# A change to a kernel

A Trainium2 kernel in raw Bass. Each change is traced through the code before it is run; then its result is given, and at the end why.

## The inputs

From the reference program:

~~~python
D_MODEL = 1024
BATCH = 1
SEQ = 256
DEPTH = 2
N_A = DEPTH // 2
N_B = DEPTH - N_A
CONV_W = 3
D_FF = 2816
N_HEADS = 16
N_KV_GROUPS = 4
HPG = N_HEADS // N_KV_GROUPS
HEAD_DIM = 64
CMP_LEN = 32
CMP_STRIDE = 16
CMP_HIDDEN = 128
SLC_LEN = 64
N_SEL = 16
WINDOW = 512
Q_BLOCK = 128
BAND = WINDOW + Q_BLOCK
N_BUCKETS = 32
MAX_DISTANCE = 128
N_KV_SLOTS = 6
EPS = 1e-6
NEG = -1e30
kernel_name = 'yoco_shortconv_nsa_hybrid'
_drawn_inputs = setup_inputs
def setup_inputs(seed: int = 0) -> dict:
    key = jax.random.key(seed)
    k = jax.random.split(key, 20)
    def nrm(kk, shape, scale):
        return jax.random.normal(kk, shape, jnp.float32) * scale
    def gain(kk, shape):
        return 1.0 + 0.02 * jax.random.normal(kk, shape, jnp.float32)
    d, f, hd = D_MODEL, D_FF, N_HEADS * HEAD_DIM
    return {
        'x': nrm(k[0], (BATCH, SEQ, d), 1.0),
        'mix_norm': gain(k[1], (DEPTH, d)),
        'a_w_in': nrm(k[2], (N_A, d, 3 * d), d ** -0.5),
        'a_conv': nrm(k[3], (N_A, CONV_W, d), CONV_W ** -0.5),
        'a_w_out': nrm(k[4], (N_A, d, d), d ** -0.5),
        'ffn_norm': gain(k[5], (DEPTH, d)),
        'ffn_up': nrm(k[6], (DEPTH, d, 2 * f), d ** -0.5),
        'ffn_conv': nrm(k[7], (DEPTH, CONV_W, 2 * f), CONV_W ** -0.5),
        'ffn_down': nrm(k[8], (DEPTH, f, d), f ** -0.5),
        'kv_norm': gain(k[9], (d,)),
        'w_kv': nrm(k[10], (d, N_KV_SLOTS * N_KV_GROUPS * HEAD_DIM), d ** -0.5),
        'cmp_pe': nrm(k[11], (2, CMP_LEN, HEAD_DIM), 0.1),
        'cmp_w1': nrm(k[12], (2, CMP_LEN * HEAD_DIM, CMP_HIDDEN), (CMP_LEN * HEAD_DIM) ** -0.5),
        'cmp_b1': nrm(k[13], (2, CMP_HIDDEN), 0.02),
        'cmp_w2': nrm(k[14], (2, CMP_HIDDEN, HEAD_DIM), CMP_HIDDEN ** -0.5),
        'b_w_qg': nrm(k[15], (N_B, d, hd + 3 * N_HEADS), d ** -0.5),
        'b_w_o': nrm(k[16], (N_B, hd, d), hd ** -0.5),
        'rel_bias': nrm(k[17], (N_BUCKETS, N_HEADS), 0.5),
        'final_norm': gain(k[18], (d,)),
    }
def setup_inputs(seed=0):
    import zlib
    import numpy as np
    out = dict(_drawn_inputs(seed))
    spreads = {}
    factors = {'ffn_norm': 3.358, 'kv_norm': 8.0, 'cmp_pe': 11.04, 'cmp_b1': 47.85, 'final_norm': 8.418}
    for name, (base, spread) in spreads.items():
        noise = np.random.default_rng([zlib.crc32(name.encode()), seed]).standard_normal(out[name].shape)
        drawn = base * np.exp(spread * noise) if base else spread * noise
        out[name] = jnp.asarray(drawn.astype(out[name].dtype))
    for name, factor in factors.items():
        out[name] = (out[name] * factor).astype(out[name].dtype)
    return out
~~~

## The kernel

This version passes the check below. Parts that the changes do not touch are left out, as marked.

~~~python
import math
from contextlib import ExitStack
import numpy as np
import concourse.bass as bass
from concourse import mybir
ALU = mybir.AluOpType
ACT = mybir.ActivationFunctionType
F32 = mybir.dt.float32
F32R = mybir.dt.float32r
P = 128
D = 1024
T = 256
KT = D // P
F = 2816
FU = F // P
AU = D // P
HEADS = 16
GROUPS = 4
HPG = HEADS // GROUPS
HD = 64
CL, CS = 32, 16
NC = (T - CL) // CS + 1
BUCKETS = 32
MAXD = 128
EPS = 1e-6
NEG = -1e30
PW = 1024
PAR = {}
_at = 0
for _name, _n in (("gains", 6 * KT), ("a_taps", 3 * AU), ("f_taps", 2 * 2 * FU * 3), ("pe", 2 * 16),
                  ("b1", 2), ("w2", 2 * HD)):
    PAR[_name] = _at
    _at += _n
NPAR = _at
GAIN = {"mix0": 0, "ffn0": 1, "kv": 2, "mix1": 3, "ffn1": 4, "final": 5}
B_ORDER = ([("cmp", t) for t in range(4)] + [("key", t) for t in range(4)] + [("val", t) for t in range(4)]
           + [("w1", 0), ("gate", 0), ("w1", 1), ("q", 0), ("w1", 2), ("w1", 3), ("q", 1)] + [("q", t) for t in range(2, 8)]
           + [("o", t) for t in range(8)])
NB = len(B_ORDER)
UP_SLOTS, DOWN_SLOTS = 6, 3
AHEAD = 6
WARM = 18
KEEP_WARM = 5
O_FIRST = B_ORDER.index(("o", 0))
Q_BEFORE = 4
Q_RING = 6
def q_index(t):
    return B_ORDER.index(("q", t))
# ... lines 49 to 65 left out
            turns[slot] = turns.get(slot, 0) + 1
            table[key] = dict(n=n, slot=slot, turn=turns[slot], prev=used.get(slot))
            used[slot] = n
    return table
def bucket_of(dist):
    half = BUCKETS // 2
    if dist < half:
        return dist
    large = half + int(np.float32(np.log(np.float32(dist) / np.float32(half))) / np.float32(math.log(MAXD / half))
                       * np.float32(BUCKETS - half))
    return min(large, BUCKETS - 1)
def one_hot_of_distances():
    hot = np.zeros((BUCKETS + 1, 512), np.float32)
    for m in range(511):
        hot[bucket_of(255 - m) if m <= 255 else BUCKETS, m] = 1.0
    return hot
def build(nc, xT, xt, par, final, hot, rel, a_up, a_down, f_up, f_down, b_up, b_down, scratch, out):
    piece = plan_pieces()
    ctx = ExitStack()
    with ctx:
        def sb(name, shape, dt=F32):
            return ctx.enter_context(nc.sbuf_tensor(name, shape, dt))
        def sem(name):
            return ctx.enter_context(nc.semaphore(name))
        x = sb("x", [P, 2, D])
        gx = sb("gx", [P, KT, 2 * T], F32R)
        gx_hi, gx_lo = (gx[:, :, n * T:(n + 1) * T] for n in range(2))
        gq_hi = sb("gq_hi", [P, KT, T], F32R)
        gq_lo = sb("gq_lo", [P, KT, T], F32R)
        w_hi = sb("w_hi", [P, UP_SLOTS + DOWN_SLOTS, PW], F32R)
        w_lo = sb("w_lo", [P, UP_SLOTS + DOWN_SLOTS, PW], F32R)
        staged = sb("staged", [P, UP_SLOTS + 1, PW])
        bias = sb("bias", [P, HEADS, T])
        x_first = bias[:, 0:KT, :]
        y = sb("y", [P, 2, 16 * 4 * NC], F32R)
        y_hi, y_lo = y[:, 0, :], y[:, 1, :]
        params = sb("params", [P, NPAR])
        rstd = sb("rstd", [P, T])
        sums = sb("sums", [P, 6])
        ones = sb("ones", [P, P])
        ident = sb("ident", [P, P])
        eps = sb("eps", [P, 1])
        vc = sb("vc", [2 * 32, 2, 2 * HD])
        WORK = 8736
        work = sb("work", [P, WORK])
        def part(at, n, rows=P):
            return work[0:rows, at:at + n]
        shifted = part(0, 3 * 2 * 258).rearrange("p (r c t) -> p r c t", r=3, c=2)
        conv = part(1548, 3 * 2 * T).rearrange("p (r c t) -> p r c t", r=3, c=2)
        squares = part(3084, 1024)
        xn = part(4400, 2 * D).rearrange("p (t a b n) -> p t a b n", t=2, a=2, b=4)
        x_parts = x[:].rearrange("p t (a b n) -> p t a b n", a=2, b=4)
        final_row = part(6448, D)
        hot_sb = part(4400, 512, BUCKETS + 1)
        table_sb = part(5424, HEADS, BUCKETS + 1)
        rows_sb = part(5440, 384, HEADS)
        rstd2 = part(5840, T)
        tokens = part(0, 2048).rearrange("p (j g t) -> p j g t", j=2, g=GROUPS)
        block_in = part(2048, 16 * 4 * NC)
        gelu = part(3008, 5 * 120).rearrange("p (k n) -> p k n", k=5)
        gateT = part(3616, T, 3 * HEADS)
        HW = 3 * T
        ends_soft = part(0, 2 * 4 * 32).rearrange("p (r k h n) -> p r k h n", r=2, k=2, h=2)
        soft = part(256, 4 * HW).rearrange("p (r n) -> p r n", r=4)
        P0 = 256 + 4 * HW
        probsT = part(P0, 2 * HW).rearrange("p (r n) -> p r n", r=2)
        ends_T = part(P0 + 2 * HW, T, 2 * 32)
        Q0 = P0 + 2 * HW + T
        qT = part(Q0, Q_RING * T).rearrange("p (i t) -> p i t", i=Q_RING)
        K0 = Q0 + Q_RING * T
        keysT = part(K0, 2 * (NC + 2 * T)).rearrange("p (a n) -> p a n", a=2)
        V0 = K0 + 2 * (NC + 2 * T)
        vals = part(V0, 2 * 512).rearrange("p (k n) -> p k n", k=2)
        assert V0 + 1024 <= WORK
        def stats_of(e, a, b):
            return stats[:, e // 2 % 2, e % 2, a:b]
        def ends_of(i):
            return ends_soft[:, i % 2, :, :, 0:NC]
        def over_ends(ap):
            return ap.rearrange("p h k -> p k h").unsqueeze(3).to_broadcast([P, 2, 2, NC])
        def span(e, n):
            at, w = SPANS[n]
            return soft[:, e % 4, at:at + w]
        stats = sb("stats", [P, 2, 2, 18])
        ends_bias = sb("ends_bias", [P, HEADS, 2, NC])
        ends_max = sb("ends_max", [P, 2, 2, 2])
        gate = sb("gate", [P, 2, 3 * HEADS])
        rowmask = sb("rowmask", [P, 1])
        rstd_t = sb("rstd_t", [P, 4])
        tiny = sb("tiny", [P, 12])
        psum = ctx.enter_context(nc.psum_tensor("bank", [P, 8, 512], F32))
        bank = [psum[:, i, :] for i in range(8)]
        landed = [sem(f"landed{s}") for s in range(UP_SLOTS + 1)]
        x_landed = [sem(f"x_landed{b}") for b in range(4)]
        par_landed, hot_landed, bias_landed = sem("par_landed"), sem("hot_landed"), sem("bias_landed")
        hi_up, lo_up, used_up = sem("hi_up"), sem("lo_up"), sem("used_up")
        hi_down, lo_down, used_down = sem("hi_down"), sem("lo_down"), sem("used_down")
        scaled, tapped, convolved, silued, y_done, y_hi_done, y_lo_done = (
            {s: sem(f"{n}_{s}") for s in ("a", "f0", "f1")}
            for n in ("scaled", "tapped", "convolved", "silued", "y_done", "y_hi_done", "y_lo_done"))
        acc_done, x_new = sem("acc_done"), sem("x_new")
        gx_hi_done, gx_lo_done = sem("gx_hi_done"), sem("gx_lo_done")
        gq_hi_done, gq_lo_done = sem("gq_hi_done"), sem("gq_lo_done")
        x_td_landed, final_landed = sem("x_td_landed"), sem("final_landed")
        squared, halved, deviated, rstd_done = sem("squared"), sem("halved"), sem("deviated"), sem("rstd_done")
        rstd_spread, rstd_ready, xn_done, xn_far, x_turned = (
            sem(n) for n in ("rstd_spread", "rstd_ready", "xn_done", "xn_far", "x_turned"))
        lo_read = {s: sem(f"lo_read_{s}") for s in ("f0", "f1")}
        padded = sem("padded")
# ... lines 175 to 186 left out
        turned0, turned1, probs0, probs1 = sem("turned0"), sem("turned1"), sem("probs0"), sem("probs1")
        headed, o_hi_done, o_lo_done = sem("headed"), sem("o_hi_done"), sem("o_lo_done")
        zeroed = sem("zeroed")
        out_done, stored = sem("out_done"), sem("stored")
        NORM = {"a": 0, "f0": 1, "b": 2, "f1": 3, "end": 4}
        GAIN_OF = {"a": "mix0", "f0": "ffn0", "b": "kv", "f1": "ffn1"}
        LAST_PIECE = {"f0": (used_down, piece[("a", "down", AU - 1, 0)]["n"]), "b": (used_down, piece[("f0", "down", FU - 1, 0)]["n"]),
                      "f1": (used_up, piece[("b", "up", NB - 1, 0)]["n"]), "end": (used_down, piece[("f1", "down", FU - 1, 0)]["n"])}
        def looped(i):
            return not isinstance(i, int)
        ROUNDS = 3
        PER = {"a": 2, "f0": 6, "f1": 6}
        def gain(name, kt):
            at = PAR["gains"] + GAIN[name] * KT + kt
            return params[:, at:at + 1]
        def tap(st, c, i, k, which):
            if st == "a":
                at = PAR["a_taps"] + 3 * k + which + 3 * PER[st] * i
            else:
                at = PAR["f_taps"] + 3 * ((int(st[1]) * 2 + c) * FU + k) + which + 3 * PER[st] * i
            return params[:, bass.ds(at, 1)]
        def piece_of(st, kind, k, c):
            return piece[(st, kind, k, c)]
        def before(q, st, kind):
            if st[0] == "f" and kind == "down":
                return max(-1 if q["prev"] is None else q["prev"], q["n"] - DOWN_SLOTS)
            return q["prev"]
        def stride(st, kind):
            return {"a": {"up": 6, "down": 2}}.get(st, {"up": 12, "down": 6})[kind]
        blocks = [y[:], gx[:].rearrange("p k m -> p (k m)").rearrange("p (n m) -> p n m", n=2)[:, :, 0:16 * 4 * NC]]
        hidden = [bank[6], bank[3]]
        def pair_bank(b):
            return bank[b // 2 % 3][:, b % 2 * T:(b % 2 + 1) * T]
        ACC = {"a": 4, "f0": 0, "b": 0, "f1": 4}
        UP = {"a": 0, "f0": 4, "f1": 0}
        TURNED = {"f0": 0, "b": 4, "f1": 4}
        ACC_BEFORE = {"f0": ACC["a"], "b": ACC["f0"], "f1": ACC["b"], "end": ACC["f1"]}
        def pair_of(st, k, n):
            at = UP[st] + 2 * (k % 2)
            return psum[:, at:at + 2, n * T:(n + 1) * T]
        def turned_x(st, kt):
            return bank[TURNED[st] + kt % 4][:, kt // 4 * T:(kt // 4 + 1) * T]
        def q_bank(t):
            return bank[{0: 1, 1: 0, 2: 2}.get(t, 7)][:, 0:T]
        block = ctx.enter_context(nc.Block())
        @block.sync
        def _(sp):
# ... lines 234 to 252 left out
            def ups(st, k, i=0):
                for c in range(3 if st == "a" else 2):
                    load(st, "up", k, c, i)
            def b_pieces(first, last):
                for b in range(first, last):
                    load("b", "up", b, 0)
            def x_tiles(b):
                sp.dma_start(x_first[:, 2 * b:2 * b + 2, :], xT[:, 2 * b:2 * b + 2, :]).then_inc(x_landed[b], 16)
# ... lines 261 to 283 left out
            for st in ("f0", "f1"):
# ... lines 285 to 298 left out
                if st == "f0":
                    b_pieces(6, NB)
                    ups("f1", 0)
                    ups("f1", 1)
            sp.wait_ge(headed, HEADS // 2)
            sp.dma_start(final_row, final).then_inc(final_landed, 16)
            for b in range(4):
# ... lines 306 to 308 left out
            sp.wait_ge(stored, 64)
        @block.gpsimd
        def _(pool):
            nc.gpsimd.memset(ones[:], 1.0).then_inc(consts_done, 1)
            nc.gpsimd.memset(ident[:], 0.0).then_inc(consts_done, 1)
            nc.gpsimd.memset(eps[:], EPS).then_inc(consts_done, 1)
            nc.gpsimd.memset(rowmask[:], 1.0).then_inc(consts_done, 1)
            pool.wait_ge(consts_done, 4)
            nc.gpsimd.affine_select(out=ident[:], in_=ident[:], compare_op=ALU.not_equal, fill=1.0, base=0,
                                    pattern=[[-1, P]], channel_multiplier=1).then_inc(consts_done, 1)
            nc.gpsimd.affine_select(out=rowmask[:], in_=rowmask[:], compare_op=ALU.is_ge, fill=0.0, base=P - CL,
                                    pattern=[[0, 1]], channel_multiplier=-1).then_inc(consts_done, 1)
            nc.gpsimd.memset(vc[:], 0.0).then_inc(consts_done, 1)
            def pads(n):
                nc.gpsimd.memset(shifted[:, :, :, 0:2], 0.0).then_inc(padded, 1)
            def rest(st, kind, k, c):
                q = piece_of(st, kind, k, c)
                hi, lo = (hi_up, lo_up) if kind == "up" else (hi_down, lo_down)
                pool.wait_ge(hi, q["n"] + 1)
                pool.wait_ge(lo, q["n"])
                nc.gpsimd.tensor_tensor(w_lo[:, q["slot"], :], staged[:, min(q["slot"], UP_SLOTS), :],
                                        w_hi[:, q["slot"], :].bitcast(F32), ALU.subtract).then_inc(lo, 1)
            pads(0)
            pool.wait_ge(rows_copied, 1)
            pool.dma_start(scratch, rows_sb).then_inc(rows_stored, 16)
            pool.wait_ge(rows_stored, 16)
            diagonals = bass.AP(tensor=scratch.tensor, offset=0, ap=[[1, P], [384, HEADS], [1, T]])
            pool.dma_start(bias[:], diagonals).then_inc(bias_landed, 16)
            nc.gpsimd.memset(ends_bias[:], NEG).then_inc(ends_ready, 1)
            pool.wait_ge(ends_ready, 1)
            pool.wait_ge(bias_landed, 16)
            nc.gpsimd.tensor_copy(ends_bias[:, :, 0, 0:NC0], bias[:, :, P + CL - 1::CS]).then_inc(ends_ready, 1)
            nc.gpsimd.tensor_copy(ends_bias[:, :, 1, :], bias[:, :, CL - 1::CS]).then_inc(ends_ready, 1)
            rest("a", "down", AU - 1, 0)
            rest("f0", "up", 1, 1)
            rest("f0", "down", FU - 1, 0)
            rest("b", "up", 3, 0)
            for j in range(2):
                pool.wait_ge(tokens_shifted, j + 1)
                if j:
                    pool.wait_ge(block_lo_done, 1)
                tok, pe_j = tokens[:, j, 0, 0:1], params[:, PAR["pe"] + 16 * j:PAR["pe"] + 16 * j + 16]
                tok = bass.AP(tensor=tok.tensor, offset=tok.offset, ap=[tok.ap[0], [2, 16], [T, GROUPS], [CS, NC]])
                pe_j = pe_j.unsqueeze(2).unsqueeze(3).to_broadcast([P, 16, GROUPS, NC])
                nc.gpsimd.tensor_tensor(block_in.rearrange("p (i g c) -> p i g c", i=16, g=GROUPS), tok, pe_j,
                                        ALU.add).then_inc(block_done, 1)
                pool.wait_ge(block_hi_done, j + 1)
                nc.gpsimd.tensor_tensor(blocks[j][:, 1, :], block_in, blocks[j][:, 0, :].bitcast(F32),
                                        ALU.subtract).then_inc(block_lo_done, 1)
            pool.wait_ge(block_lo_done, 2)
            for r in range(2):
                nc.gpsimd.memset(ends_soft[:, r, :, :, NC:32], 0.0).then_inc(zeroed, 1)
            def lower_ends(i):
                pool.wait_ge(ends_maxed, i + 1)
                nc.gpsimd.tensor_tensor(ends_of(i), ends_of(i), over_ends(ends_max[:, i % 2]), ALU.subtract).then_inc(ends_lowered, 1)
            def rest_half(b, h):
                q = piece_of("b", "up", b, 0)
                cols = slice(h * 512, h * 512 + 512)
                if h == 0:
                    pool.wait_ge(hi_up, q["n"] + 1)
                    pool.wait_ge(lo_up, q["n"])
                r = nc.gpsimd.tensor_tensor(w_lo[:, q["slot"], cols], staged[:, q["slot"], cols],
                                            w_hi[:, q["slot"], cols].bitcast(F32), ALU.subtract)
                if h:
                    r.then_inc(lo_up, 1)
            lower_ends(0)
            for e in range(HEADS):
                pool.wait_ge(weighted, e + 1)
                for n in NEAR:
                    q = nc.gpsimd.tensor_scalar(span(e, n), span(e, n), stats_of(e, 12 + n, 13 + n), None, ALU.mult)
                q.then_inc(normed, 1)
                if e % 2:
                    nc.gpsimd.tensor_tensor(ends_of(e // 2), ends_of(e // 2), over_ends(stats[:, e // 2 % 2, :, 12:14]),
                                            ALU.mult).then_inc(ends_weighted, 1)
                elif e + 2 < HEADS:
                    lower_ends(e // 2 + 1)
                if e in REST_AFTER:
                    rest_half(*REST_AFTER[e])
            pool.wait_ge(headed, HEADS // 2)
            pads(1)
            rest("f1", "up", 1, 1)
            rest("f1", "down", FU - 1, 0)
        @block.scalar
        def _(act):
            preloads = []
            def preload(func):
                n = len(preloads)
                preloads.append(func)
                nc.scalar.activation(tiny[:, n:n + 1], eps[:], func)
            act.wait_ge(consts_done, 3)
            preload(ACT.Copy)
            def lead(st, kind, k, c, i=0):
                q = piece_of(st, kind, k, c)
                move = stride(st, kind) * i
                s = min(q["slot"], UP_SLOTS)
# ... lines 404 to 413 left out
            def square(t, cols, at):
                nc.scalar.activation(squares[:, cols], x[:, t, cols], ACT.Square,
                                     accum_out=sums[:, at:at + 1]).then_inc(squared, 1)
# ... lines 417 to 440 left out
                def root(t):
                    act.wait_ge(squared, 4 * k - 2 + 2 * t + 2)
                    act.wait_ge(halved, 2 * (k - 1) + t + 1)
                    nc.scalar.activation(rstd_t[:, 2 + t:3 + t], sums[:, 2 * t + 1:2 * t + 2], ACT.Sqrt, bias=sums[:, 4 + t:5 + t],
                                         scale=1.0 / D).then_inc(deviated, 1)
# ... lines 446 to 522 left out
            UB = piece[("b", "up", 0, 0)]["n"]
            for b, (what, t) in enumerate(B_ORDER):
                if b in (2, 4):
                    j = b // 2 - 1
                    act.wait_ge(b_evacuated, 2 * j + 2)
                    nc.scalar.activation(tokens[HD:P, j, :, 0:T - 1], tokens[0:HD, j, :, 1:T], ACT.Copy).then_inc(tokens_shifted, 1)
                if b in (6, 12):
                    j = 0 if b == 6 else 1
# ... lines 531 to 547 left out
            def exps(e):
                act.wait_ge(biased, e + 1)
                if e >= 4:
                    act.wait_ge(recipd, e - 3)
                for n in range(2, 6):
                    q = nc.scalar.activation(span(e, n), span(e, n), ACT.Exp, scale=-1.0,
                                             bias=stats_of(e, n, n + 1), accum_out=stats_of(e, 6 + n, 7 + n))
                q.then_inc(exped, 1)
                if e % 2 == 0:
                    act.wait_ge(ends_lowered, e // 2 + 1)
                    nc.scalar.activation(ends_of(e // 2), ends_of(e // 2), ACT.Exp).then_inc(ends_exped, 1)
            def keep_turned(h):
                act.wait_ge(turned0, h + 1)
                if h >= 2:
                    act.wait_ge(headed, h // 2)
                nc.scalar.activation(probsT[:, h % 2, 0:512], bank[4][:], ACT.Copy).then_inc(probs0, 1)
            def lead_heads(i):
                act.wait_ge(headed, i + 1)
                nc.scalar.activation(gx_hi[:, i, :].rearrange("p (k t) -> p k t", k=2), backwards(bank[6][:, 0:T]),
                                     ACT.Copy).then_inc(o_hi_done, 1)
# ... lines 568 to 583 left out
        def _(dve):
            def rest(st, kind, k, c, i=0):
                q = piece_of(st, kind, k, c)
                move = stride(st, kind) * i
                s = min(q["slot"], UP_SLOTS)
                hi, lo = (hi_up, lo_up) if kind == "up" else (hi_down, lo_down)
                dve.wait_ge(hi, q["n"] + 1 + move)
                if (st, kind, k, c) in AFTER_POOL and not looped(i):
                    dve.wait_ge(lo, q["n"])
                n = 8 * 3 * HEADS if st == "b" and B_ORDER[k][0] == "gate" else PW
                nc.vector.tensor_tensor(w_lo[:, q["slot"], 0:n], staged[:, s, 0:n], w_hi[:, q["slot"], 0:n].bitcast(F32),
                                        ALU.subtract).then_inc(lo, 1)
# ... lines 596 to 615 left out
            def residual(st, b):
                k = NORM[st]
                if b < 3:
                    dve.wait_ge(acc_done, 3 * (k - 1) + b + 1)
                else:
                    done, n = LAST_PIECE[st]
                    dve.wait_ge(done, n + 1)
                xb = x[:, b // 2, b % 2 * 512:b % 2 * 512 + 512]
                nc.vector.tensor_tensor(xb, xb, bank[ACC_BEFORE[st] + b][:], ALU.add).then_inc(x_new, 1)
            def half(st, t):
                k = NORM[st]
                dve.wait_ge(squared, 4 * k - 2 + 2 * t + 1)
                nc.vector.tensor_scalar(sums[:, 4 + t:5 + t], sums[:, 2 * t:2 * t + 1], 1.0 / D, EPS, ALU.mult, ALU.add).then_inc(halved, 1)
            def inverse(st, t):
                k = NORM[st]
                dve.wait_ge(deviated, 2 * k - 1 + t + 1)
                nc.vector.reciprocal(rstd_t[:, t:t + 1], rstd_t[:, 2 + t:3 + t]).then_inc(rstd_done, 1)
                dve.wait_ge(rstd_done, 2 * k - 1 + t + 1)
# ... lines 634 to 736 left out
            UB = piece[("b", "up", 0, 0)]["n"]
            def query(t):
                dve.wait_ge(used_up, UB + q_index(t) + 1)
                nc.vector.tensor_scalar(backwards(qT[:, t % Q_RING, :]), q_bank(t).rearrange("p (k t) -> p k t", k=2), HD ** -0.5,
                                        None, ALU.mult).then_inc(b_evacuated, 1)
            for b, (what, t) in enumerate(B_ORDER):
# ... lines 743 to 745 left out
                if what == "cmp":
                    j, a = t // 2, t % 2
                    for p in range(2):
                        q = nc.vector.tensor_copy(tokens[0:HD, j, 2 * a + p, :], src[HD * p:HD * p + HD, :])
                    q.then_inc(b_evacuated, 1)
                elif what == "key":
# ... lines 752 to 761 left out
                                            ALU.add).then_inc(pre_gelu, 1)
                    dve.wait_ge(pre_gelu, 2 * j + 1)
                    nc.vector.tensor_tensor(z_j, z_j, hidden[j][:, 60:120], ALU.add).then_inc(pre_gelu, 1)
                if (what, t) == ("w1", 2):
                    dve.wait_ge(gate_turned, 1)
                    dve.wait_ge(consts_done, 7)
                    nc.vector.tensor_scalar(gate[:].rearrange("p k n -> p (k n)"), bank[7][:, T:T + 6 * HEADS], 1.0, None,
                                            ALU.add).then_inc(gate_step, 1)
                    dve.wait_ge(gate_step, 1)
                    nc.vector.reciprocal(gate[:], gate[:]).then_inc(gate_step, 1)
                    dve.wait_ge(gate_step, 2)
                    first = gate[:, 0, 0:3 * HEADS:3]
                    nc.vector.tensor_scalar(first, first, rowmask[:], None, ALU.mult).then_inc(gate_done, 1)
                z, a1, a2, th, hid = (gelu[:, n, :] for n in range(5))
                if (what, t) == ("w1", 3):
                    dve.wait_ge(pre_gelu, 4)
                    nc.vector.tensor_tensor(a1, z, z, ALU.mult).then_inc(gelu_step, 1)
                    dve.wait_ge(gelu_step, 1)
                    nc.vector.tensor_scalar(a1, a1, 0.044715, 1.0, ALU.mult, ALU.add).then_inc(gelu_step, 1)
                    dve.wait_ge(gelu_step, 2)
                    nc.vector.tensor_tensor(a2, a1, z, ALU.mult).then_inc(gelu_step, 1)
                if (what, t) == ("q", 2):
                    dve.wait_ge(gelu_tanh, 1)
                    nc.vector.tensor_scalar(th, th, 1.0, 0.5, ALU.add, ALU.mult).then_inc(gelu_step, 1)
                    dve.wait_ge(gelu_step, 4)
                    nc.vector.tensor_tensor(hid, th, z, ALU.mult).then_inc(hidden_done, 1)
                if what == "q":
                    query(t)
                if (what, t) == ("q", 2):
                    dve.wait_ge(cmp_mm, 1)
                    for p in range(2):
                        nc.vector.tensor_copy(keysT[HD * p:HD * p + HD, :, 0:NC],
                                              bank[6][0:HD, 128:128 + 60].rearrange("p (a q c) -> p a q c", a=2, q=2)[:, :, p, :])
                    for p in range(2):
                        q = nc.vector.tensor_copy(vc[32 * p:32 * p + NC, :, HD * p:HD * p + HD],
                                                  bank[6][32 * p:32 * p + NC, 256:512].rearrange("p (a q c) -> p a q c", a=2, q=2)[:, :, p, :])
                    q.then_inc(cmp_done, 1)
                if (what, t) == ("q", Q_BEFORE - 1):
                    break
                rest("b", "up", b + AHEAD, 0)
            dve.wait_ge(bias_landed, 16)
            dve.wait_ge(ends_ready, 3)
            dve.wait_ge(zeroed, 2)
            dve.wait_ge(gate_done, 1)
            def ends_and_maximum(i):
                at = bank[0][:, 0:NC]
                src = bass.AP(tensor=at.tensor, offset=at.offset, ap=[at.ap[0], [512 + P, 2], [1024, 2], [1, NC]])
                h = head_of(2 * i)
                nc.vector.tensor_tensor(ends_of(i), src, ends_bias[:, h:h + HPG + 1:HPG].rearrange("p h k n -> p k h n"),
                                        ALU.add).then_inc(ends_biased, 1)
                dve.wait_ge(ends_biased, i + 1)
                nc.vector.tensor_reduce(ends_max[:, i % 2].rearrange("p h k -> p k h"), ends_of(i), mybir.AxisListType.X,
                                        ALU.max).then_inc(ends_maxed, 1)
            def bias_and_maximum(e):
                h = head_of(e)
                dve.wait_ge(scored, e // 2 + 1)
                if e >= 4:
                    dve.wait_ge(turned1, e - 2 - e % 2)
                s0, s1 = bank[2 * (e % 2)], bank[2 * (e % 2) + 1]
                near = bias[:, h, P:T]
                slc_near, slc_far = s0[:, NC:NC + P], s1[:, P + NC:P + NC + T]
                win_near, win_far = s1[:, 0:P], s0[:, NC + P:NC + P + T]
                if e % 2 == 0:
                    ends_and_maximum(e // 2)
                srcs = [(slc_near, near), (slc_far, bias[:, h, :]), (win_near, near), (win_far, bias[:, h, :])]
                for n, (sc, bi) in enumerate(srcs, 2):
                    q = nc.vector.tensor_tensor_reduce(span(e, n), sc, bi, -1.0, 3.0e38, ALU.add, ALU.min,
                                                       stats_of(e, n, n + 1))
                q.then_inc(biased, 1)
            def weigh(g):
                h = head_of(g)
                if g % 2 == 0:
                    i = g // 2
                    dve.wait_ge(ends_exped, i + 1)
                    nc.vector.tensor_reduce(stats[:, i % 2, :, 6:8].rearrange("p h k -> p k h"), ends_of(i),
                                            mybir.AxisListType.X, ALU.add).then_inc(ends_summed, 1)
                    dve.wait_ge(ends_summed, i + 1)
                dve.wait_ge(exped, g + 1)
                nc.vector.reciprocal(stats_of(g, 12, 18), stats_of(g, 6, 12)).then_inc(recipd, 1)
                dve.wait_ge(recipd, g + 1)
                w = stats_of(g, 12, 18).rearrange("p (b k) -> p b k", b=3)
                nc.vector.tensor_tensor(w, w, gate[:, :, 3 * h:3 * h + 3].rearrange("p k b -> p b k"),
                                        ALU.mult).then_inc(weighted, 1)
                dve.wait_ge(weighted, g + 1)
                for n in FAR:
                    q = nc.vector.tensor_scalar(span(g, n), span(g, n), stats_of(g, 12 + n, 13 + n),
                                                None, ALU.mult)
                q.then_inc(normed_far, 1)
            def keep_turned(g):
                dve.wait_ge(turned1, g + 1)
                if g >= 2:
                    dve.wait_ge(headed, g // 2)
                q = nc.vector.tensor_copy(probsT[:, g % 2, 512:768], bank[5][:, 0:T])
                if g % 2:
                    q = nc.vector.tensor_copy(ends_T, bank[5][0:2 * 32, T:2 * T])
                q.then_inc(probs1, 1)
            def rest_heads(i):
                dve.wait_ge(o_hi_done, i + 1)
                nc.vector.tensor_tensor(gx_lo[:, i, :].rearrange("p (k t) -> p k t", k=2), backwards(bank[6][:, 0:T]),
                                        gx_hi[:, i, :].bitcast(F32).rearrange("p (k t) -> p k t", k=2),
                                        ALU.subtract).then_inc(o_lo_done, 1)
            bias_and_maximum(0)
            bias_and_maximum(1)
            query(4)
            for i in range(HEADS // 2 - 1):
                weigh(2 * i)
                bias_and_maximum(2 * i + 2)
                weigh(2 * i + 1)
                keep_turned(2 * i)
                bias_and_maximum(2 * i + 3)
                if i >= 1:
                    rest_heads(i - 1)
                if i % 2 and i < 6:
                    query(Q_HALVES + i // 2)
                keep_turned(2 * i + 1)
            weigh(HEADS - 2)
            rest("b", "up", q_index(5) + AHEAD, 0)
            weigh(HEADS - 1)
            rest("b", "up", q_index(6) + AHEAD, 0)
            keep_turned(HEADS - 2)
            rest_heads(HEADS // 2 - 2)
            rest("b", "up", q_index(7) + AHEAD, 0)
            keep_turned(HEADS - 1)
            rest_heads(HEADS // 2 - 1)
            for q in WHILE_O[:-1]:
                rest(*q)
            norm("f1", meanwhile=SOON("f1"))
            dve.wait_ge(padded, 2)
            stage("f1", [])
            norm("end")
        @block.tensor
        def _(pe):
            def three(out_ap, whi, wlo, xhi, xlo, start, stop):
                nc.tensor.matmul(out_ap, whi, xhi, start=start, stop=False, skip_group_check=True)
                nc.tensor.matmul(out_ap, whi, xlo, start=False, stop=False, skip_group_check=True)
                return nc.tensor.matmul(out_ap, wlo, xhi, start=False, stop=stop, skip_group_check=True)
            def product(q, dst, xh, xl, first, move=0, fresh=None, hi_sem=None):
                s = q["slot"]
                pe.wait_ge(lo_up, q["n"] + 1 + move)
                for kt in range(KT):
                    if fresh is not None:
                        pe.wait_ge(fresh, hi_sem + kt + 1)
                    mm = three(dst, w_hi[:, s, kt * P:kt * P + P], w_lo[:, s, kt * P:kt * P + P],
                               xh[:, kt, :], xl[:, kt, :], first and kt == 0, kt == KT - 1)
                mm.then_inc(used_up, 1)
            def both(out_ap, s, kt, start, stop):
                cols = slice(kt * P, kt * P + P)
                nc.tensor.matmul(out_ap, w_hi[:, s, cols], gx[:, kt, :], start=start, stop=False, skip_group_check=True)
                return nc.tensor.matmul(out_ap[:, 0:T], w_lo[:, s, cols], gx_hi[:, kt, :], start=False, stop=stop, skip_group_check=True)
            def up_a(k, i=0):
                fresh = (gx_lo_done, 0) if k == 0 else (None, None)
                if k >= 2:
                    pe.wait_ge(scaled["a"], k - 1 + PER["a"] * i)
                for c in range(3):
                    dst = bank[2 * (k % 2) + c // 2][:, c % 2 * T:(c % 2 + 1) * T]
                    product(piece_of("a", "up", k, c), dst, gx_hi, gx_lo, c % 2 == 0, stride("a", "up") * i, *fresh)
            def up_f(st, k, i=0):
                if k >= 2:
                    pe.wait_ge(scaled[st], k - 1 + PER[st] * i)
                for c in range(2):
                    q = piece_of(st, "up", k, c)
                    dst, s = bank[UP[st] + 2 * (k % 2) + c], q["slot"]
                    pe.wait_ge(hi_up, q["n"] + 1 + stride(st, "up") * i)
                    for kt in range(KT):
                        nc.tensor.matmul(dst, w_hi[:, s, kt * P:kt * P + P], gx[:, kt, :], start=kt == 0, stop=False, skip_group_check=True)
                    pe.wait_ge(lo_up, q["n"] + 1 + stride(st, "up") * i)
                    for kt in range(KT):
                        mm = nc.tensor.matmul(dst[:, 0:T], w_lo[:, s, kt * P:kt * P + P], gx_hi[:, kt, :], start=False, stop=kt == KT - 1,
                                              skip_group_check=True)
                    mm.then_inc(used_up, 1)
            def turn_x(st):
                k = NORM[st]
                pe.wait_ge(x_new, 4 * (k - 1) + 1)
                for n in range(KEEP_WARM):
                    nc.tensor.matmul(bank[ACC_BEFORE[st]][:, 0:P], ones[:], ones[:], start=True, stop=True)
                for t in range(2):
                    for c in range(4):
# ... lines 939 to 946 left out
            def unit_0(st):
                for c in range(2):
                    pe.wait_ge(lo_up, piece_of(st, "up", 0, c)["n"] + 1)
                for kt in range(KT):
                    pe.wait_ge(gx_lo_done, 8 * NORM[st] + kt + 1)
                    for c in range(2):
                        mm = both(bank[UP[st] + c], piece_of(st, "up", 0, c)["slot"], kt, kt == 0, kt == KT - 1)
                        if kt == KT - 1:
                            mm.then_inc(used_up, 1)
# ... lines 956 to 968 left out
            def share(acc, first, last, s, yh, yl):
                for b in range(4):
                    t, h = slice(b // 2 * P, b // 2 * P + P), slice(b % 2 * 512, b % 2 * 512 + 512)
                    mm = three(bank[acc + b], yh[:, t], yl[:, t], w_hi[:, s, h], w_lo[:, s, h], first, last)
                    if last and b < 3:
                        mm.then_inc(acc_done, 1)
                return mm
            def down(st, k, i=0):
                ring = 2 if st == "a" else 3
                r = k % ring
                q = piece_of(st, "down", k, 0)
                pe.wait_ge(y_lo_done[st], k + 1 + PER[st] * i)
                pe.wait_ge(lo_down, q["n"] + 1 + stride(st, "down") * i)
                first = not looped(i) and k == 0
                last = not looped(i) and k == (AU if st == "a" else FU) - 1
                share(ACC[st], first, last, q["slot"], y_hi[:, r * T:(r + 1) * T], y_lo[:, r * T:(r + 1) * T]).then_inc(used_down, 1)
            def spread():
                pe.wait_ge(rstd_done, 1)
                pe.wait_ge(consts_done, 6)
                for t in range(2):
                    mm = nc.tensor.transpose(bank[5][:, t * P:t * P + P], rstd_t[:, t:t + 1].to_broadcast([P, P]), ident[:])
                mm.then_inc(rstd_spread, 1)
            def stage(st):
                if st == "a":
# ... lines 993 to 995 left out
                    pe.wait_ge(table_done, 1)
                    nc.tensor.matmul(bank[4][0:HEADS, 0:384], table_sb, hot_sb[:, 0:384], start=True, stop=True).then_inc(rows_done, 1)
                    up_a(1)
                    for k in (2, 3):
# ... lines 1000 to 1021 left out
            for n in range(WARM):
                nc.tensor.matmul(bank[5][:, 0:P], ones[:], ones[:], start=True, stop=True)
            stage("a")
            stage("f0")
            UB = piece[("b", "up", 0, 0)]["n"]
            def queries(t):
                if t == 3:
                    pe.wait_ge(gate_done, 1)
                elif t > 3:
                    pe.wait_ge(b_evacuated, 8 + t)
                product(piece_of("b", "up", q_index(t), 0), q_bank(t), gq_hi, gq_lo, True)
            def half_queries(t, n):
                q = piece_of("b", "up", q_index(t), 0)
                s = q["slot"]
                if n == 0:
                    pe.wait_ge(b_evacuated, 8 + t)
                    pe.wait_ge(lo_up, q["n"] + 1)
                for kt in range(4 * n, 4 * n + 4):
                    mm = three(q_bank(t), w_hi[:, s, kt * P:kt * P + P], w_lo[:, s, kt * P:kt * P + P], gq_hi[:, kt, :], gq_lo[:, kt, :],
                               kt == 0, kt == KT - 1)
                if n:
                    mm.then_inc(used_up, 1)
            def compressed():
                pe.wait_ge(hidden_done, 1)
                hid = gelu[:, 4, :]
                w2 = params[:, PAR["w2"]:PAR["w2"] + 2 * HD]
                nc.tensor.matmul(bank[6][0:HD, 128:188], w2[:, 0:HD], hid[:, 0:60], start=True, stop=True)
                for g in range(GROUPS):
                    at = 32 * (g % 2)
                    mm = nc.tensor.matmul(bank[6][at:at + NC, 256 + HD * g:256 + HD * g + HD], hid[:, 60 + NC * g:60 + NC * g + NC],
                                          w2[:, HD:2 * HD], start=True, stop=True)
                mm.then_inc(cmp_mm, 1)
            turn_x("b")
            cmp_pair(0)
            cmp_pair(1)
            for b in range(4, q_index(Q_BEFORE - 1) + 1):
# ... lines 1058 to 1089 left out
                elif what == "w1":
# ... lines 1091 to 1093 left out
                    for i8 in range(8):
                        i = 8 * (t % 2) + i8
                        nc.tensor.matmul(hidden[j][:, 0:120].rearrange("p (a n) -> p a n", a=2), w_hi[:, s, i8 * P:i8 * P + P],
                                         blocks[j][:, :, 60 * i:60 * i + 60], start=i == 0, stop=i == 15, skip_group_check=True)
                        mm = nc.tensor.matmul(hidden[j][:, 0:60], w_lo[:, s, i8 * P:i8 * P + P],
                                              blocks[j][:, 0, 60 * i:60 * i + 60], start=False, stop=i == 15, skip_group_check=True)
                elif what == "gate":
                    pe.wait_ge(gq_lo_done, 8)
# ... lines 1102 to 1105 left out
            def scores(i):
                a = i // HPG
                pe.wait_ge(b_evacuated, 8 + max(i + 1, 3))
                if i >= 1:
                    pe.wait_ge(biased, 2 * i)
                rows = [slice(HD * p, HD * p + HD) for p in range(2)]
                near, far = ([qT[rows[p], i % Q_RING, t * P:t * P + P] for p in range(2)] for t in range(2))
                beside = NC + P
                for p in range(2):
                    nc.tensor.matmul(bank[2 * p][:, 0:beside], near[p], keysT[rows[p], a, 0:beside], start=True, stop=True)
                for p in range(2):
                    nc.tensor.matmul(bank[2 * p][:, beside:beside + T], far[p], keysT[rows[p], a, NC + T:NC + 2 * T], start=True, stop=True)
                for p in range(2):
                    nc.tensor.matmul(bank[2 * p + 1][:, 0:P], near[p], keysT[rows[p], a, NC + T:NC + T + P], start=True, stop=True)
                for p in range(2):
                    mm = nc.tensor.matmul(bank[2 * p + 1][:, P:P + NC + T], far[p], keysT[rows[p], a, 0:NC + T], start=True, stop=True)
                mm.then_inc(scored, 1)
            def turn(g):
                pe.wait_ge(normed, g + 1)
                pe.wait_ge(normed_far, g + 1)
                if g >= 1:
                    pe.wait_ge(probs0, g)
                slc0, slc1, win0, win1 = (SPANS[n][0] for n in (2, 3, 4, 5))
                for n, at in enumerate((slc0, slc1, win0, win1)):
                    mm = nc.tensor.transpose(bank[4][:, n * P:n * P + P], soft[:, g % 4, at:at + P], ident[:])
                mm.then_inc(turned0, 1)
                if g >= 1:
                    pe.wait_ge(probs1, g)
                for n, at in enumerate((slc1, win1)):
                    mm = nc.tensor.transpose(bank[5][:, n * P:n * P + P], soft[:, g % 4, at + P:at + T], ident[:])
                if g % 2:
                    pe.wait_ge(ends_weighted, g // 2 + 1)
                    for n in range(2):
                        both = ends_soft[:, g // 2 % 2, n].rearrange("p h n -> p (h n)")
                        mm = nc.tensor.transpose(bank[5][0:2 * 32, T + n * P:T + n * P + P], both, ident[:])
                mm.then_inc(turned1, 1)
            def attend(i):
                pe.wait_ge(probs0, 2 * i + 2)
                pe.wait_ge(probs1, 2 * i + 2)
                if i >= 1:
                    pe.wait_ge(o_lo_done, i)
                a = i // HPG
                dst = [bank[6][HD * p:HD * p + HD, 0:T] for p in range(2)]
                slc, win = ([vals[:, :, n * T + HD * (2 * a + p):n * T + HD * (2 * a + p) + HD] for p in range(2)] for n in range(2))
                for p in range(2):
                    nc.tensor.matmul(dst[p], slc[p][:, 0], probsT[:, p, 0:T], start=True, stop=False, skip_group_check=True)
                for p in range(2):
                    nc.tensor.matmul(dst[p], win[p][:, 0], probsT[:, p, T:2 * T], start=False, stop=False, skip_group_check=True)
                for p in range(2):
                    nc.tensor.matmul(dst[p][:, P:T], slc[p][:, 1], probsT[:, p, 512:640], start=False, stop=False, skip_group_check=True)
                for p in range(2):
                    nc.tensor.matmul(dst[p][:, P:T], win[p][:, 1], probsT[:, p, 640:768], start=False, stop=False, skip_group_check=True)
                nc.tensor.matmul(bank[6][:, 0:T], vc[:, a, :], ends_T, start=False, stop=True,
                                 skip_group_check=True).then_inc(headed, 1)
            def project(i):
                if i == 0:
                    pe.wait_ge(biased, HEADS)
                pe.wait_ge(o_lo_done, i + 1)
                q = piece_of("b", "up", O_FIRST + i, 0)
                pe.wait_ge(lo_up, q["n"] + 1)
                share(ACC["b"], i == 0, i == 7, q["slot"], gx_hi[:, i, :], gx_lo[:, i, :]).then_inc(used_up, 1)
            pe.wait_ge(cmp_done, 1)
            pe.wait_ge(vals_done, 2)
            scores(0)
            queries(4)
            scores(1)
            for i in range(HEADS // 2 - 2):
                turn(2 * i)
                half_queries(Q_HALVES + i // 2, i % 2)
                turn(2 * i + 1)
                scores(i + 2)
                attend(i)
            turn(HEADS - 4)
            turn(HEADS - 3)
            project(0)
            attend(HEADS // 2 - 2)
            project(1)
            turn(HEADS - 2)
            project(2)
            turn(HEADS - 1)
            project(3)
            attend(HEADS // 2 - 1)
            for i in range(4, 8):
                project(i)
            stage("f1")
SPANS = [None, None, (0, P), (P, T), (P + T, P), (2 * P + T, T)]
Q_HALVES = 5
LEAD_AFTER = {1: 4, 3: 5, 7: 6, 11: 7}
NEAR, FAR = (2, 4), (3, 5)
REST_AFTER = {5: (q_index(Q_BEFORE - 1) + AHEAD, 0), 7: (q_index(Q_BEFORE - 1) + AHEAD, 1),
              9: (q_index(Q_BEFORE) + AHEAD, 0), 11: (q_index(Q_BEFORE) + AHEAD, 1)}
def head_of(e):
    i, p = e // 2, e % 2
    return (2 * (i // HPG) + p) * HPG + i % HPG
def backwards(ap):
    return ap.rearrange("p (k t) -> p k t", k=2)[:, :, ::-1]
NOTHING = ([], [], [])
AFTER_POOL = {("b", "up", q_index(Q_BEFORE + 1) + AHEAD, 0), ("f0", "down", 0, 0), ("f0", "up", 2, 0), ("b", "up", 4, 0), ("f1", "down", 0, 0), ("f1", "up", 2, 0)}
def UPS(st, k, i=0):
    return [(st, "up", k, c, i) for c in range(3 if st == "a" else 2)]
def B_PIECES(a, b):
    return [("b", "up", k, 0) for k in range(a, b)]
def AHEAD_A(k, i=0):
    up = UPS("a", k + 2, i)
    return up[:1], up[1:], [("a", "down", k, 0, i)]
def AHEAD_F(st, k, i=0):
    up = UPS(st, k + 2, i)
    return up[:1], up[1:], [(st, "down", k + 1, 0, i)]
def SOON(st):
    return [(st, "down", 0, 0)] + UPS(st, 2)
WHILE_O = B_PIECES(NB - 2, NB) + UPS("f1", 0) + UPS("f1", 1)
def kernel(x, mix_norm, a_w_in, a_conv, a_w_out, ffn_norm, ffn_up, ffn_conv, ffn_down, kv_norm, w_kv, cmp_pe,
# ... lines 1218 to 1222 left out
    feat = lambda v: np.asarray(v).reshape(-1, P).T
    hd = HEADS * HD
    gains = np.concatenate([feat(v) for v in (mix_norm[0], ffn_norm[0], kv_norm, mix_norm[1], ffn_norm[1], final_norm)], 1)
    a_taps = np.asarray(a_conv)[0].reshape(3, AU, P).transpose(2, 1, 0).reshape(P, -1)
# ... lines 1227 to 1231 left out
    f_up = np.stack([tiles(w, 2 * FU).reshape(2, FU, P, PW).transpose(1, 0, 2, 3) for w in np.asarray(ffn_up)])
    kv = np.asarray(w_kv).reshape(D, 6, GROUPS * HD)
    kv_tiles = lambda s: list(tiles(kv[:, s], 2))
    val = np.concatenate([kv[:, 3], kv[:, 5]], 1).reshape(4, 2, P, 512).transpose(0, 2, 1, 3).reshape(4, P, PW)
    w1 = np.asarray(cmp_w1).reshape(2, 2, 8, P, P).transpose(0, 1, 3, 2, 4).reshape(4, P, PW)
    qg = np.asarray(b_w_qg)[0]
    heads = [head_of(e) for e in range(HEADS)]
    q = tiles(qg[:, :hd].reshape(D, HEADS, HD)[:, heads].reshape(D, hd), 8)
    g = np.zeros((P, PW), qg.dtype)
    g[:, :8 * 3 * HEADS] = qg[:, hd:].reshape(KT, P, 3 * HEADS).transpose(1, 0, 2).reshape(P, -1)
    sets = {"cmp": kv_tiles(0) + kv_tiles(1), "key": kv_tiles(2) + kv_tiles(4), "val": list(val), "w1": list(w1),
            "gate": [g], "q": list(q)}
    b_up = np.stack([sets[what][t] for what, t in B_ORDER[:O_FIRST]])
    b_down = np.asarray(b_w_o)[0].reshape(HEADS, HD, D)[heads].reshape(8, P, PW)
    arrays = {
        "xT": np.asarray(x)[0].T.reshape(KT, P, T).transpose(1, 0, 2), "xt": np.asarray(x)[0].reshape(2, P, D).transpose(1, 0, 2),
# ... lines 1248 to 1251 left out
    arrays = {k: c(v) for k, v in arrays.items()}
    nc = bacc.Bacc("TRN2", target_bir_lowering=False, num_devices=1)
    args = [nc.dram_tensor(f"in_{k}", v.shape, F32, kind="ExternalInput").ap() for k, v in arrays.items()]
    scratch = nc.dram_tensor("bias_rows", [HEADS, 384], F32, kind="Internal").ap()
    out = nc.dram_tensor("out", (P, 2, D), F32, kind="ExternalOutput").ap()
# ... lines 1257 to 1260 left out
~~~

## The check

Each version is built for the chip and then run in the instruction-level simulator with its race detector on. The run must end, and the outputs must be finite and agree with the reference within bounds. A version can fail by a data race, a semaphore race, a deadlock, NaN or inf, wrong values, a read of memory that it has not written, or a refusal by the build. The simulator fills memory that was never written with NaN and refuses most reads of bytes that still belong to an earlier tile.

## Change 1, to the kernel above

~~~diff
--- before.py
+++ after.py
@@ -105,7 +105,7 @@
         ones = sb("ones", [P, P])
         ident = sb("ident", [P, P])
         eps = sb("eps", [P, 1])
-        vc = sb("vc", [2 * 32, 2, 2 * HD])
+        vc = sb("vc", [P, 2, 2 * HD])
         WORK = 8736
         work = sb("work", [P, WORK])
         def part(at, n, rows=P):
@@ -129,7 +129,7 @@
         soft = part(256, 4 * HW).rearrange("p (r n) -> p r n", r=4)
         P0 = 256 + 4 * HW
         probsT = part(P0, 2 * HW).rearrange("p (r n) -> p r n", r=2)
-        ends_T = part(P0 + 2 * HW, T, 2 * 32)
+        ends_T = part(P0 + 2 * HW, T)
         Q0 = P0 + 2 * HW + T
         qT = part(Q0, Q_RING * T).rearrange("p (i t) -> p i t", i=Q_RING)
         K0 = Q0 + Q_RING * T
@@ -358,6 +358,7 @@
             pool.wait_ge(block_lo_done, 2)
             for r in range(2):
                 nc.gpsimd.memset(ends_soft[:, r, :, :, NC:32], 0.0).then_inc(zeroed, 1)
+            nc.gpsimd.memset(ends_T, 0.0).then_inc(zeroed, 1)
             def lower_ends(i):
                 pool.wait_ge(ends_maxed, i + 1)
                 nc.gpsimd.tensor_tensor(ends_of(i), ends_of(i), over_ends(ends_max[:, i % 2]), ALU.subtract).then_inc(ends_lowered, 1)
@@ -801,7 +802,7 @@
                 rest("b", "up", b + AHEAD, 0)
             dve.wait_ge(bias_landed, 16)
             dve.wait_ge(ends_ready, 3)
-            dve.wait_ge(zeroed, 2)
+            dve.wait_ge(zeroed, 3)
             dve.wait_ge(gate_done, 1)
             def ends_and_maximum(i):
                 at = bank[0][:, 0:NC]
@@ -853,7 +854,7 @@
                     dve.wait_ge(headed, g // 2)
                 q = nc.vector.tensor_copy(probsT[:, g % 2, 512:768], bank[5][:, 0:T])
                 if g % 2:
-                    q = nc.vector.tensor_copy(ends_T, bank[5][0:2 * 32, T:2 * T])
+                    q = nc.vector.tensor_copy(ends_T[0:2 * 32, :], bank[5][0:2 * 32, T:2 * T])
                 q.then_inc(probs1, 1)
             def rest_heads(i):
                 dve.wait_ge(o_hi_done, i + 1)
@@ -1155,8 +1156,9 @@
                     nc.tensor.matmul(dst[p][:, P:T], slc[p][:, 1], probsT[:, p, 512:640], start=False, stop=False, skip_group_check=True)
                 for p in range(2):
                     nc.tensor.matmul(dst[p][:, P:T], win[p][:, 1], probsT[:, p, 640:768], start=False, stop=False, skip_group_check=True)
-                nc.tensor.matmul(bank[6][:, 0:T], vc[:, a, :], ends_T, start=False, stop=True,
-                                 skip_group_check=True).then_inc(headed, 1)
+                for p in range(2):
+                    mm = nc.tensor.matmul(dst[p], vc[:, a, HD * p:HD * p + HD], ends_T, start=False, stop=True, skip_group_check=True)
+                mm.then_inc(headed, 1)
             def project(i):
                 if i == 0:
                     pe.wait_ge(biased, HEADS)
~~~

### Trace

**Step 1. The diff, hunk by hunk.**
- `vc` grows from 64 to 128 partitions, with free shape 2 x 128 unchanged.
- `ends_T` becomes a 128-partition view of `work`, at the same columns.
- Pool gains `memset(ends_T, 0.0)` with one more increment on `zeroed`.
- DVE waits for `zeroed` 3 instead of 2.
- DVE `keep_turned` copies into `ends_T[0:2 * 32, :]`.
- PE `attend`: one 64-row, 128-column matmul into bank 6 becomes two 128-row, 64-column matmuls into `dst[p]`. The `headed` increment sits on the second.

**Step 2. `vc`: space and contents.** A tensor costs its free bytes whatever its partition count, here 2 x 128 x 4 = 1024 bytes, and the allocator already reserves those on all 128 partitions. There is no growth. Who writes rows 64 to 127? `nc.gpsimd.memset(vc[:], 0.0).then_inc(consts_done, 1)` now covers them. Counting `consts_done`: four memsets, two `affine_select`, one memset of `vc`, total 7. DVE does `dve.wait_ge(consts_done, 7)` at ("w1", 2), which precedes ("q", 2) in `B_ORDER` (w1 0, gate, w1 1, q 0, w1 2, w1 3, q 1, q 2). At ("q", 2) it copies rows 32p to 32p+14 of `vc` and increments `cmp_done`. PE has `pe.wait_ge(cmp_done, 1)` before `scores(0)`. So Pool's zeros reach PE through DVE, in every row.

**Step 3. Columns of `ends_T`.** HW = 3 x 256 = 768. P0 = 256 + 4 x 768 = 3328. `ends_T` starts at 3328 + 1536 = 4864 and ends at 5120, which is Q0. `probsT` ends exactly at 4864 and `qT` starts at 5120, so neither neighbour is touched by the memset. `part(at, n)` with rows=P gives `work[0:128, 4864:5120]`; slicing `[0:64, :]` gives the old view. Start partition 0 is unchanged for the copy.

**Step 4. Does the new memset hit live data under other names?** Printed views crossing 4864 to 5120 are `xn` (4400 to 6448, all partitions) and `hot_sb` (4400 to 4912, 33 rows). `squares` ends at 4108, `tokens` at 2048, `block_in` at 3008, `gelu` at 3608, `gateT` at 3872, `table_sb` starts at 5424, `rstd2` at 5840. 

`hot_sb` is read by PE in stage "a", in the matmul that increments `rows_done`. `xn` is last used before this point by norm "b", for `turn_x("b")` on PE. The Pool memset is placed after `pool.wait_ge(block_lo_done, 2)`. Walking back: the second `block_lo_done` follows `pool.wait_ge(tokens_shifted, 2)`. ACT increments that after `act.wait_ge(b_evacuated, 4)` (j = 1, 2 x 1 + 2). DVE increments `b_evacuated` after copying the cmp products of pieces 2 and 3 from PSUM. Those products contract over all eight kt, so they need every `gx` tile of norm "b", which comes from the transposed `xn`. PE issues `turn_x("b")` before `cmp_pair(0)`, and the Trainium skill's TensorE page states that matmuls complete in program order. Stage "a"'s read of `hot_sb` is earlier on the same queue. The chain PE, DVE, ACT, Pool therefore covers both readers and, through them, the writers of `xn`. `norm`, `cmp_pair` and the body of `turn_x` are partly left out; the data dependence itself needs this order.

**Step 5. Does anything after the memset lose data to it?** The first later writer of these columns is `keep_turned(1)` on DVE. DVE has passed `dve.wait_ge(zeroed, 3)` first. `zeroed` gets 1 in each trip r = 0, 1 and 1 from the new memset: total 3, all needed by the wait, so no two sets of increments can meet it. A hidden wait on `zeroed` cannot be judged. `keep_turned(0)` skips `ends_T` because `g % 2` is 0.

**Step 6. Can the larger wait hang?** The memset has no wait of its own after `block_lo_done` 2, and Pool only blocks afterwards in `lower_ends(0)` on `ends_maxed` 1. DVE reaches `ends_and_maximum(0)` after `zeroed` 3. The order memset, `zeroed`, DVE, `ends_maxed`, Pool has no cycle.

**Step 7. PE's read of rows 64 to 127 of `ends_T`.** For i = 0, `attend(0)` waits `probs1` 2. The second increment comes from DVE's `keep_turned(1)`, after DVE waited for all of `zeroed`. Zeros are therefore visible transitively. Rows 0 to 63 come from `bank[5][0:64, T:2T]`, all 256 columns, filled by two transposes. For i = 3, `keep_turned(7)` waits `headed` 3 and rewrites only rows 0 to 63 after `attend(2)` has read; the zero rows stay. For i = 7, `keep_turned(15)` waits `headed` 7, and `attend(7)` waits `probs1` 16. Nothing printed rewrites rows 64 to 127 between.

**Step 8. The later reuse as `xn` in norm "f1".** Could it now overtake the wider read? `residual("f1", b)` waits `acc_done` or `used_up` from `share` in `project(7)`, issued after `attend(7)`. In-order completion puts the reads of all 128 rows before it, so the reuse remains ordered.

**Step 9. Matmul shapes.** lhsT is `vc[:, a, HD * p:HD * p + HD]`, [128, 64]; rhs `ends_T` is [128, 256]; output `dst[p]` is [64, 256] at partitions 0 or 64. Contraction rows agree at 128, both start at partition 0, and 256 fp32 is under one bank. This is the same tile form as `slc[p][:, 0]` against `probsT`, also 128 rows into 64 columns. Both operands are F32. No different row tiles meet in bank 6.

**Step 10. Values.** Head p's compressed values lie at rows 32p to 32p+14, columns 64p to 64p+63. For p = 0, rows 32 to 46 in columns 0 to 63 are zero, so only head 0's probabilities count. For p = 1, the mirror case holds. Added rows multiply 0 by 0, not NaN. The old single matmul gave the same block-diagonal product.

**Step 11. Accumulation bits.** `slc` for p = 0 starts with start=True over quadrants 0 and 1, all 256 columns; p = 1 over quadrants 2 and 3. The skill's PSUM page confines clearing to quadrants written. Both new matmuls have start=False, so each adds onto its own half.

**Step 12. `headed`.** One increment per `attend`, now on p = 1's matmul; p = 0's completes first. Waits such as `headed >= i + 1` on ACT and `HEADS // 2` on sync keep their counts.

**Step 13. Forecast.** No fault follows from the printed lines. The riskiest access is the memset of columns 4864 to 5120 over the former `xn`; it is closed by `pool.wait_ge(block_lo_done, 2)`, through `tokens_shifted` and the cmp products. The version is expected to pass, with the residual doubt in left-out lines.

Verdict before the run: it passes the check (chance of passing: 94 in 100).

### Result

The version passed the check. It also gave the right result on a Trainium2 chip.

## Why change 1 passed

A near version failed with a data race:

~~~text
RaceCondition: Serialization hazard (Pool instruction with Q7 core 4 writing SBUF partitions 64-79 then Pool instruction with Q7 core 0 writing SBUF partitions 64-79): the earlier instruction is Pool instruction #28 and engine Pool is only synchronized with Pool instructions through #26 when the current instruction issues; two Q7 cores both reading, or both writing, the same 16 SBUF partitions at the same time can corrupt data and hang the Pool engine (seen on trn2 hardware). Make the Pool engine wait for the earlier instruction's completion before it issues the current one.
Earlier instruction:
[cut]
~~~

From that version to this one:

~~~diff
--- before.py
+++ after.py
@@ -359,5 +359,5 @@
             for r in range(2):
                 nc.gpsimd.memset(ends_soft[:, r, :, :, NC:32], 0.0).then_inc(zeroed, 1)
-            nc.gpsimd.memset(ends_T[2 * 32:P, :], 0.0).then_inc(zeroed, 1)
+            nc.gpsimd.memset(ends_T, 0.0).then_inc(zeroed, 1)
             def lower_ends(i):
                 pool.wait_ge(ends_maxed, i + 1)
~~~

The fragile place is the added Pool memset, issued straight after the two `ends_soft` memsets with no wait between. Those cover all 128 partitions from start 0, so core 4 serves partitions 64-79. `nc.gpsimd.memset(ends_T, 0.0)` also starts at partition 0: core k gets the same 16 partitions as before, and each core keeps its own order.

The near version wrote `ends_T[2 * 32:P, :]`. Cores count from the operand's start partition, so core 0 took partitions 64-79 while core 4 could still be writing there for the earlier instruction. The message names exactly that: core 4, then core 0, both writing SBUF partitions 64-79, with Pool synchronised only through #26. Instruction #28 is likely an `ends_soft` memset; the message does not print its operand. Different columns do not help, because the hazard is per partition group, not per byte.

The rule comes from the message. The Trainium skill's GPSIMD page supports its premise: consecutive Pool instructions are no barrier between cores.

Reuse of the former `xn` columns is held separately by the chain through `tokens_shifted` and the cmp products, and PE's read of the zeros by DVE's `dve.wait_ge(zeroed, 3)`.

The trace in hindsight. The forecast was right. Steps 2, 4, 5 and 7 carry it for ordering and values: who zeroes rows 64 to 127, when, and who reads them. The recounts agree: 4864 to 5120 for `ends_T`, 7 for `consts_done`, 3 for `zeroed`, 16 for `probs1`.

The trace has a gap: it never set the new memset beside the two `ends_soft` memsets on Pool, or asked which core serves which partitions. Step 13 ranks the `xn` overlap as riskiest, while the near version's run shows the start partition deciding. Step 4 leans on left-out parts of `norm`, `cmp_pair` and `turn_x`, and step 5 leaves open a hidden wait on `zeroed`; the simulator run settles both for the checker.

To carry over. When a Pool instruction is added next to others with no wait between, compare their start partitions: a different start puts other Q7 cores on the same 16 partitions, even where the bytes are disjoint.
